# A change to a kernel

A Trainium2 kernel in raw Bass. Each change is traced through the code before it is run; then its result is given, and at the end why.

## The inputs

From the reference program:

~~~python
D_MODEL = 1024
BATCH = 1
SEQ = 512
DEPTH = 2
ALPHA = (2 * DEPTH) ** 0.25
BETA = (8 * DEPTH) ** -0.25
LN_EPS = 1e-5
A_HEADS = 8
A_HEAD_DIM = 64
IDX_HEADS = 8
IDX_DIM = 64
TOPK_MAX = 256
Q_BLOCK = 128
G_HEADS = 4
G_DK = 128
G_DV = 128
G_RANK = 16
G_TAU = 16.0
G_CHUNK = 64
M_INNER = 2 * D_MODEL
M_HEADS = 4
M_DH = M_INNER // M_HEADS
M_CONV = 4
M_QKV_BLOCK = 4
M_CHUNK = 64
D_FF = 4 * D_MODEL
A_WIDTH = A_HEADS * A_HEAD_DIM
G_WIDTH = G_HEADS * G_DV
EVEN_SPLITS = (A_HEADS * A_HEAD_DIM, A_HEAD_DIM, A_HEAD_DIM,
               IDX_HEADS * IDX_DIM, IDX_DIM, IDX_HEADS,
               G_HEADS * G_DK, G_HEADS * G_DK, G_HEADS * G_DV, G_HEADS * G_DV, G_RANK)
EVEN_COLS = sum(EVEN_SPLITS)
kernel_name = "hybrid_dsa_gla_mlstm_deepnorm"
_drawn_inputs = setup_inputs
def setup_inputs(seed: int = 0) -> dict:
    key = jax.random.key(seed)
    ks = iter(jax.random.split(key, 32))
    def nrm(shape, scale):
        return jax.random.normal(next(ks), shape, jnp.float32) * scale
    NE = (DEPTH + 1) // 2
    NO = DEPTH // 2
    nblk = M_INNER // M_QKV_BLOCK
    f_bias = jnp.linspace(3.0, 6.0, M_HEADS, dtype=jnp.float32)[None, :] + nrm((NO, M_HEADS), 0.01)
    i_bias = nrm((NO, M_HEADS), 0.1)
    return {
        "x": nrm((BATCH, SEQ, D_MODEL), 1.0),
        "ev_w_in": nrm((NE, D_MODEL, EVEN_COLS), D_MODEL ** -0.5),
        "ev_g_w2": nrm((NE, G_RANK, G_HEADS * G_DK), G_RANK ** -0.5),
        "ev_g_b2": nrm((NE, G_HEADS * G_DK), 0.1),
        "ev_g_norm": 1.0 + nrm((NE, G_HEADS, G_DV), 0.02),
        "ev_w_out": nrm((NE, A_WIDTH + G_WIDTH, D_MODEL), (A_WIDTH + G_WIDTH) ** -0.5 * BETA),
        "od_w_in": nrm((NO, D_MODEL, 2 * M_INNER), D_MODEL ** -0.5),
        "od_conv_w": nrm((NO, M_CONV, M_INNER), M_CONV ** -0.5),
        "od_conv_b": nrm((NO, M_INNER), 0.02),
        "od_w_q": nrm((NO, nblk, M_QKV_BLOCK, M_QKV_BLOCK), M_QKV_BLOCK ** -0.5),
        "od_w_k": nrm((NO, nblk, M_QKV_BLOCK, M_QKV_BLOCK), M_QKV_BLOCK ** -0.5),
        "od_w_v": nrm((NO, nblk, M_QKV_BLOCK, M_QKV_BLOCK), M_QKV_BLOCK ** -0.5),
        "od_w_gate": nrm((NO, 3 * M_INNER, 2 * M_HEADS), (3 * M_INNER) ** -0.5),
        "od_b_gate": jnp.concatenate([i_bias, f_bias], axis=-1),
        "od_skip": 1.0 + nrm((NO, M_INNER), 0.02),
        "od_norm": 1.0 + nrm((NO, M_HEADS, M_DH), 0.02),
        "od_w_out": nrm((NO, M_INNER, D_MODEL), M_INNER ** -0.5 * BETA),
        "ln1_g": 1.0 + nrm((DEPTH, D_MODEL), 0.02),
        "ln1_b": nrm((DEPTH, D_MODEL), 0.02),
        "ln2_g": 1.0 + nrm((DEPTH, D_MODEL), 0.02),
        "ln2_b": nrm((DEPTH, D_MODEL), 0.02),
        "mlp_w1": nrm((DEPTH, D_MODEL, D_FF), D_MODEL ** -0.5),
        "mlp_w2": nrm((DEPTH, D_FF, D_MODEL), D_FF ** -0.5 * BETA),
    }
def setup_inputs(seed=0):
    import zlib
    import numpy as np
    out = dict(_drawn_inputs(seed))
    spreads = {}
    factors = {'ev_g_w2': 3.042,
     'ev_g_b2': 7.019,
     'ev_g_norm': 8.0,
     'od_conv_b': 4.598,
     'od_skip': 8.0,
     'od_norm': 8.0}
    for name, (base, spread) in spreads.items():
        noise = np.random.default_rng([zlib.crc32(name.encode()), seed]).standard_normal(out[name].shape)
        drawn = base * np.exp(spread * noise) if base else spread * noise
        out[name] = __import__('jax').numpy.asarray(drawn.astype(out[name].dtype))
    for name, factor in factors.items():
        out[name] = (out[name] * factor).astype(out[name].dtype)
    return out
~~~

## The kernel

This version passes the check below. Parts that the changes do not touch are left out, as marked.

~~~python
from contextlib import ExitStack
import concourse.bass as bass
from concourse import mybir
F32 = mybir.dt.float32
F32R = mybir.dt.float32r
U32 = mybir.dt.uint32
ALU = mybir.AluOpType
ACT = mybir.ActivationFunctionType
AX = mybir.AxisListType
P = 128
SLOTS = 8
WIDE = 512
# ... lines 13 to 15 left out
A_HEADS, A_DIM, TOPK = 8, 64, 128
G_HEADS, G_DIM, G_RANK, G_TAU = 4, 128, 16, 16.0
M_HEADS, M_CONV, M_BLK = 4, 4, 4
def hybrid_trunk(nc, x, ev_w_in, ev_g_w2, ev_g_b2, ev_g_norm, ev_w_out, od_w_in, od_conv_w, od_conv_b,
                 od_w_q, od_w_k, od_w_v, od_w_gate, od_b_gate, od_skip, od_norm, od_w_out,
                 ln1_g, ln1_b, ln2_g, ln2_b, mlp_w1, mlp_w2, out):
    _, S, D = x.shape
    T = S // P
    KD = D // P
    DEPTH = ln1_g.shape[0]
    ALPHA = (2 * DEPTH) ** 0.25
    FF = mlp_w1.shape[2]
    CH = FF // WIDE
    INNER = od_w_out.shape[1]
    DH = INNER // M_HEADS
    CT = DH // P
# ... lines 32 to 45 left out
    LAPS = [column_lap(w_in, IQ, 512), small_lap, column_lap(w_in, AQ, 512), column_lap(w_in, GQ, 512),
            column_lap(w_in, GK, 512), column_lap(w_in, GV, 512), column_lap(w_in, GR, 512),
            column_lap(ev_w_out[0], 0, WIDE), column_lap(ev_w_out[0], WIDE, WIDE)]
    L_IQ, L_SMALL, L_AQ, L_GQ, L_GK, L_GV, L_GR, L_WO = range(8)
# ... lines 50 to 59 left out
    L_XM = len(LAPS)
# ... lines 61 to 73 left out
    def sem(name):
        return top.enter_context(nc.semaphore(name))
    def sbuf(scope, name, shape, dt=F32):
        return scope.enter_context(nc.sbuf_tensor(name, shape, dt))
    with top:
        resid = sbuf(top, "resid", [P, T, D])
# ... lines 80 to 82 left out
        x_space = sbuf(top, "x_space", [P, 2 * KD, S])
# ... lines 84 to 89 left out
        ps = top.enter_context(nc.psum_tensor("ps", [P, 8, WIDE], F32))
# ... lines 91 to 100 left out
        act_step = sem("act_step")
        pool_step = sem("pool_step")
# ... lines 103 to 105 left out
        def stepper(eng, name, semaphore):
            def step(ins):
                n_step[name] += 1
                ins.then_inc(semaphore, 1)
                eng.wait_ge(semaphore, n_step[name])
            return step
# ... lines 112 to 116 left out
        def load_lap(sp, lap, ks=range(SLOTS)):
# ... lines 118 to 132 left out
        def round_lap(act, lap, ks=range(SLOTS)):
            if not isinstance(lap, int) or lap < N_LAPS:
                for k in ks:
                    round_tile(act, lap, k, WIDTHS.get(lap, WIDE) if isinstance(lap, int) else WIDE)
        def split_lap(dve, lap, ks=range(SLOTS)):
            if not isinstance(lap, int) or lap < N_LAPS:
                for k in ks:
                    split_tile(dve, lap, k, WIDTHS.get(lap, WIDE) if isinstance(lap, int) else WIDE)
# ... lines 141 to 201 left out
        def bank_as_tiles(b):
            return ps[:, b, :].rearrange("p (k q) -> p k q", k=4)
# ... lines 204 to 220 left out
        HEAD_KS, TAIL_KS = range(0, 1), range(1, SLOTS)
# ... lines 222 to 237 left out
        def norm_store(sp, space):
            for t in range(T):
                wait_norm(sp, space, t)
                sp.dma_start(out[0, t * P:(t + 1) * P, :], resid[:, t, :]).then_inc(out_stored, 16)
            sp.wait_ge(out_stored, 16 * T)
        def norm_dve(dve, space, lap, adds, final=False):
# ... lines 244 to 259 left out
            def scale(t):
# ... lines 261 to 263 left out
                ins = dve.tensor_scalar(resid[:, t, :], resid[:, t, :], mv[:, t, 0:1], rstd[:, t:t + 1],
                                        ALU.subtract, ALU.mult)
                if t < T - 1:
                    ins.then_inc(norm_scaled, 1)
                else:
# ... lines 269 to 271 left out
                    dve.tensor_tensor(resid[:, t, :], resid[:, t, :], b_all[:], ALU.add).then_inc(norm_last, 1)
# ... lines 273 to 282 left out
        def norm_pool(pool, space):
# ... lines 284 to 286 left out
            for t in range(T - 1):
                pool.wait_ge(norm_scaled, i * (T - 1) + t + 1)
                step(pool.tensor_tensor(resid[:, t, :], resid[:, t, :], g_all[:], ALU.mult))
                pool.tensor_tensor(resid[:, t, :], resid[:, t, :], b_all[:], ALU.add).then_inc(norm_y, 1)
        def norm_act(act, space, lap, final=False):
            i, mv, rstd = space[0], space[6], space[7]
            def root(t):
                act.wait_ge(norm_var, i * T + t + 1)
                act.activation(rstd[:, t:t + 1], mv[:, t, 1:2], ACT.Sqrt, bias=eps[:, 0:1]).then_inc(norm_std, 1)
# ... lines 296 to 304 left out
            if not final:
                round_lap(act, lap + 1, HEAD_KS)
            turned(T - 1)
        def norm_pe(pe, space, t):
            wait_norm(pe, space, t)
            transpose_pe(pe, resid, t)
        even = ExitStack()
# ... lines 312 to 323 stand in the diff
                step = stepper(pool, "pool", pool_step)
                step(pool.memset(ident[:], 0.0))
# ... lines 326 to 329 left out
                step(pool.memset(tri_tau[:], 1.0 / G_TAU))
                step(pool.affine_select(out=tri_tau[:], in_=tri_tau[:], compare_op=ALU.is_ge, fill=0.0, base=0,
# ... lines 332 to 342 left out
                step(pool.affine_select(out=level_mask[:, 7, :], in_=level_mask[:, 7, :], compare_op=ALU.not_equal,
                                        fill=1.0, base=0, pattern=[[-1, P]], channel_multiplier=1))
# ... lines 345 to 352 stand in the diff
                act.wait_ge(g_w2_zero, 1)
                act.dma_start(g_w2[0:G_RANK, :], ev_g_w2[0]).then_inc(params, 16)
# ... lines 355 to 368 stand in the diff
        gkT = sbuf(gla_in, "gkT", [P, G_HEADS, S])
        gv = sbuf(gla_in, "gv", [P, T, WIDE])
        gr = sbuf(gla_in, "gr", [P, T, WIDE])
        misc = sbuf(gla_in, "misc", [P, S])
        iwT, lrT = misc[64:72, :], misc[96:P, :]
        cat = sbuf(gla_in, "cat", [P, T, D])
        dsa_in = ExitStack()
# ... lines 376 to 381 stand in the diff
        ikT = sbuf(idx, "ikT", [P, S])
        iw = sbuf(idx, "iw", [P, T, 8])
        avT_all = sbuf(idx, "avT", [P, S])
# ... lines 385 to 401 stand in the diff
                for lap in range(L_IQ + 1, L_GR + 3):
                    load_lap(sp, lap)
            @block.tensor
            def _(pe):
                pe.wait_ge(xp_lo, n_xp[0])
                lap_T(pe, L_IQ, full_banks(0))
                lap_T(pe, L_SMALL, [(ps[:, 4, :], 0, P), (ps[0:96 + G_RANK, 5, :], P, 96 + G_RANK)])
                pe.wait_ge(proj_out, O_IQ)
                lap_T(pe, L_AQ, full_banks(0))
                pe.wait_ge(proj_out, O_SMALL)
                for t in range(T):
                    pe.transpose(ps[:, 6, 8 * t:8 * t + 8], iwT[:, t * P:(t + 1) * P], ident[64:72, 64:72])
                for t in range(T):
                    mm = pe.transpose(ps[:, 6, 64 + 64 * t:128 + 64 * t], avT[:, t * P:(t + 1) * P],
                                      ident[64:P, 64:P])
                mm.then_inc(small_turned, 1)
                pe.wait_ge(keys_doubled, 32)
                pe.wait_ge(proj_out, O_TURNED)
                for u, (b, h) in enumerate(ITEMS):
                    if u >= 4:
                        pe.wait_ge(relu_done, u - 3)
# ... lines 423 to 440 stand in the diff
                    act.activation(dst, src, ACT.Copy, scale=scale).then_inc(proj_out, 1)
# ... lines 442 to 447 stand in the diff
                round_lap(act, L_AQ)
                act.wait_ge(w_used, lap_done(L_SMALL))
# ... lines 450 to 454 left out
                act.wait_ge(proj_out, O_SMALL)
# ... lines 456 to 463 left out
                for u, (b, h) in enumerate(ITEMS):
                    act.wait_ge(logits_done, u + 1)
                    if u >= 4:
# ... lines 467 to 473 stand in the diff
                act.wait_ge(w_used, lap_done(L_GK))
                copy_banks(gkT, 4)
                round_lap(act, L_GR)
                act.wait_ge(w_used, lap_done(L_GV))
                copy_banks(gv, 0)
                round_lap(act, L_WO)
# ... lines 480 to 496 stand in the diff
                dve.wait_ge(proj_out, O_TURNED)
                for u, (b, h) in enumerate(ITEMS):
                    n = (b + 1) * P
                    dve.wait_ge(relu_done, u + 1)
                    if h == 0:
                        ins = dve.tensor_scalar(score[:, b - 1, 0:n], relu_buf[:, u % 4, 0:n], iw[:, b, 0:1], None,
                                                ALU.mult)
                    else:
                        dve.wait_ge(score_added, u)
                        ins = dve.scalar_tensor_tensor(out=score[:, b - 1, 0:n], in0=relu_buf[:, u % 4, 0:n],
# ... lines 507 to 512 stand in the diff
                    dve.wait_ge(causal_done, b)
                    for r in range(TOPK // 8):
                        src = score[:, b - 1, 0:n] if r == 0 else left[:, 0:n]
                        step(dve.max(best8[:], src))
                        step(dve.match_replace(out=left[:, 0:n], in_to_replace=best8[:], in_values=src, imm_value=NEG))
                        if tiles and r % 5 != 0:
                            split_tile(dve, *tiles.pop(0))
                    dve.tensor_scalar(key_mask[:, b, 0:n], left[:, 0:n], NEG / 3, MASKED, ALU.is_gt,
# ... lines 521 to 530 stand in the diff
                def causal(ap, fill):
                    return pool.affine_select(out=ap, in_=ap, compare_op=ALU.is_ge, fill=fill, base=0,
# ... lines 533 to 535 left out
                for b in range(1, T):
                    pool.wait_ge(score_added, b * A_HEADS)
# ... lines 538 to 541 left out
        idx.close()
        mix = ExitStack()
        s_neg = sbuf(mix, "s_neg", [P, 2, S])
        prob = sbuf(mix, "prob", [P, 2, S])
        probT = sbuf(mix, "probT", [P, 2, S])
# ... lines 547 to 557 stand in the diff
        state = sbuf(mix, "state", [P, 2, 3, G_DIM])
        g_norm = sbuf(mix, "g_norm", [P, WIDE])
        g_stat = sbuf(mix, "g_stat", [P, T, 6])
        g_mv = sbuf(mix, "g_mv", [P, T, G_HEADS, 2])
# ... lines 562 to 579 stand in the diff
        STEPS = range(N_LEV + FIRST + 5)
        def item_at(step, ahead=0):
            i = step - FIRST_ITEM + ahead
            return i if 0 <= i < len(QH) else None
        def level_at(step, ahead=0):
            n = step - FIRST + ahead
            return n if 0 <= n < N_LEV else None
        def head_after(step, steps):
            h, lev = divmod(step - FIRST - steps, LEV)
            return h if lev == LEV - 1 and 0 <= h < G_HEADS else None
        def blocks_of(ap, half):
            return ap.rearrange("p (b j) -> p b j", j=2 * half)
        with nc.Block() as block:
            @block.sync
            def _(sp):
                sp.dma_start(g_norm[:], ev_g_norm[0:1].rearrange("o h d -> o (h d)").broadcast_to([P, WIDE])
                             ).then_inc(g_norm_landed, 16)
            @block.tensor
            def _(pe):
# ... lines 599 to 605 left out
                def turn(i):
# ... lines 607 to 610 left out
                    for kt in range(b + 1):
                        mm = pe.transpose(ps[:, 2, kt * P:(kt + 1) * P], prob[:, i % 2, kt * P:(kt + 1) * P], ident[:])
                    mm.then_inc(pt_done, 1)
                def values(i):
# ... lines 615 to 618 left out
                    for kt in range(b + 1):
                        mm = pe.matmul(ps[:, 3, h * A_DIM:(h + 1) * A_DIM], probT[:, i % 2, kt * P:(kt + 1) * P],
                                       av[:, kt, :], start=(kt == 0), stop=(kt == b))
                    mm.then_inc(pv_done, 1)
# ... lines 623 to 636 stand in the diff
                        pe.wait_ge(s_ready, 3 * h)
                    for c in range(T - 1):
                        mm = pe.transpose(ps[:, 6, c * P:(c + 1) * P], k_end[:, c * P:(c + 1) * P], ident[:])
                    mm.then_inc(kend_turned, 1)
                def contributions(h):
                    pe.wait_ge(kend_out, h + 1)
                    for c in range(T - 1):
                        cs, hs = slice(c * P, (c + 1) * P), slice(h * P, (h + 1) * P)
                        mm = pe.matmul(ps[:, 6, cs], k_endT[:, cs], gv[:, c, hs], start=True, stop=True)
                    mm.then_inc(su_mm, 1)
# ... lines 647 to 660 stand in the diff
                    if item_at(i) is not None:
                        scores(item_at(i))
                    if item_at(i, -1) is not None:
# ... lines 664 to 676 stand in the diff
                        contributions(head_after(i, 2))
                    if head_after(i, 3) is not None:
# ... lines 679 to 682 left out
            def _(act):
                step = stepper(act, "act", act_step)
                def exponential(i):
# ... lines 686 to 690 left out
                    act.activation(prob[:, i % 2, 0:n], s_neg[:, i % 2, 0:n], ACT.Exp, scale=-1.0,
                                   bias=min_neg[:, i:i + 1], accum_out=row_sum[:, i:i + 1]).then_inc(exp_done, 1)
                def copy_pt(i):
# ... lines 694 to 697 left out
                    act.activation(probT[:, i % 2, 0:n], ps[:, 2, 0:n], ACT.Copy).then_inc(pt_out, 1)
                def exp_level(n):
                    lev = n % LEV
                    act.wait_ge(diff_ready, n + 1)
                    if lev < 7:
# ... lines 703 to 705 left out
                        act.activation(e[:, :, :half], d[:, :, :half], ACT.Exp, scale=-1.0).then_inc(expd_ready, 1)
                    else:
                        act.activation(expd[:, n % 4, :], diff[:, n % 4, :], ACT.Exp, scale=-1.0).then_inc(expd_ready, 1)
                def copy_keys(h):
# ... lines 710 to 712 left out
                    act.activation(k_endT[:], ps[:, 6, 0:3 * P], ACT.Copy).then_inc(kend_out, 1)
                for i in STEPS:
                    if item_at(i) is not None:
# ... lines 716 to 728 stand in the diff
                        copy_keys(head_after(i, 1))
                act.wait_ge(var_ready, G_HEADS)
# ... lines 731 to 743 stand in the diff
                    if n >= 2:
                        pool.wait_ge(lev_mm, n - 1)
                    if lev == 1 and h >= 1:
                        pool.wait_ge(kend_turned, h)
# ... lines 748 to 760 stand in the diff
                def mask(i):
                    b, h = QH[i]
# ... lines 763 to 766 left out
                    dve.tensor_tensor_reduce(out=s_neg[:, i % 2, 0:n], in0=ps[:, i % 2, 0:n], in1=key_mask[:, b, 0:n],
                                             scale=-A_DIM ** -0.5, scalar=3.0e38, op0=ALU.add, op1=ALU.min,
                                             accum_out=min_neg[:, i:i + 1]).then_inc(s_masked, 1)
                def normalise(b):
                    dve.wait_ge(pv_done, (b + 1) * A_HEADS)
                    hs = slice(b * A_HEADS, (b + 1) * A_HEADS)
                    step(dve.reciprocal(row_inv[:, hs], row_sum[:, hs]))
                    dve.tensor_tensor(cat[:, b, 0:A_HEADS * A_DIM].rearrange("p (h d) -> p h d", h=A_HEADS),
                                      ps[:, 3, :].rearrange("p (h d) -> p h d", h=A_HEADS),
                                      row_inv[:, hs].unsqueeze(2).broadcast_to([P, A_HEADS, A_DIM]),
# ... lines 777 to 783 stand in the diff
                    b = blocks_of(bcum[:, h, :], half)
                    dve.tensor_tensor(blocks_of(diff[:, n % 4, :], half), b,
                                      b[:, :, ref:ref + 1].broadcast_to([P, S // (2 * half), 2 * half]),
                                      ALU.subtract).then_inc(diff_ready, 1)
                def keep(n):
                    h, lev = divmod(n, LEV)
                    dve.wait_ge(lev_mm, n + 1)
                    if lev == 0 and h >= 2:
                        dve.wait_ge(o_mm, h - 1)
                    if n == 0:
# ... lines 794 to 802 stand in the diff
                    if h >= 2:
                        dve.wait_ge(o_mm, h - 1)
                    for c in range(T - 1):
                        if c == 0:
                            ins = dve.tensor_copy(state[:, h % 2, 0, :], ps[:, 6, 0:P])
                        else:
                            dve.wait_ge(s_ready, h * 3 + c)
                            ins = dve.scalar_tensor_tensor(out=state[:, h % 2, c, :], in0=state[:, h % 2, c - 1, :],
                                                           scalar=ebcum[:, h, (c + 1) * P - 1:(c + 1) * P],
                                                           in1=ps[:, 6, c * P:(c + 1) * P], op0=ALU.mult, op1=ALU.add)
                        ins.then_inc(s_ready, 1)
                def norm_head(h):
                    dve.wait_ge(o_mm, h + 1)
                    for c in range(T):
                        ins = dve.bn_stats(g_stat[:, c, :], ps[:, 7, c * P:(c + 1) * P])
                    step(ins)
                    for c in range(T):
                        ins = dve.bn_aggr(g_mv[:, c, h, :], g_stat[:, c, :])
                    ins.then_inc(var_ready, 1)
                    dve.wait_ge(var_ready, h + 1)
                    dve.wait_ge(sg_ready, T)
                    for c in range(T):
                        hs = slice(h * P, (h + 1) * P)
# ... lines 826 to 843 stand in the diff
                        normalise(item_at(i, -2) // A_HEADS)
# ... lines 845 to 848 left out
                dve.wait_ge(o_gated, T * G_HEADS)
                dve.wait_ge(std_ready, 1)
                step(dve.reciprocal(g_std[:], g_std[:]))
                for c in range(T):
                    o = cat[:, c, WIDE:].rearrange("p (h d) -> p h d", h=G_HEADS)
                    ins = dve.tensor_tensor(o, o, g_std[:, c, :].unsqueeze(2).broadcast_to([P, G_HEADS, G_DIM]), ALU.mult)
# ... lines 855 to 1017 left out
        NC = INNER // P
# ... lines 1019 to 1057 left out
        val = sbuf(odd, "val", [P, T, INNER])
# ... lines 1059 to 1070 left out
        bd_ready, v_mm, v_out, gates_mm, gate_out = (sem("bd_ready"), sem("v_mm"), sem("v_out"), sem("gates_mm"),
                                                     sem("gate_out"))
        PAD = M_CONV - 1
        with nc.Block() as block:
# ... lines 1075 to 1080 left out
            def _(pool):
# ... lines 1082 to 1090 left out
                for ct in range(NC):
                    if ct >= 2:
                        pool.wait_ge(v_mm, ct - 1)
                    pool.tensor_tensor(bd_v[:, ct % 2, :].rearrange("p (j e) -> p j e", e=M_BLK), bd_mask[:],
                                       blk[:, 2, ct, :].unsqueeze(1).broadcast_to([P, P // M_BLK, M_BLK]),
                                       ALU.mult).then_inc(bd_ready, 1)
            @block.tensor
            def _(pe):
                def from_group(g):
                    for j in range(CT):
                        ct = g * CT + j
                        pe.wait_ge(bd_ready, ct + 1)
                        if ct >= 3:
                            pe.wait_ge(v_out, ct - 2)
                        for t in range(T):
                            mm = pe.matmul(ps[:, 4 + ct % 3, t * P:(t + 1) * P],
                                           xm[:, g % 2, j, PAD + t * P:PAD + (t + 1) * P], bd_v[:, ct % 2, :],
                                           start=True, stop=True)
                        mm.then_inc(v_mm, 1)
# ... lines 1110 to 1112 left out
                    for j in range(CT):
                        ct = g * CT + j
                        pe.wait_ge(xc_ready, ct + 1)
                        mm = pe.matmul(ps[0:36, 7, :], g_mat[:, 0, ct, :], xcT[:, ct, :], start=False,
                                       stop=(ct == NC - 1))
                    mm.then_inc(gates_mm, 1)
# ... lines 1119 to 1125 left out
                pe.wait_ge(xm_out, CT * M_HEADS)
                from_group(M_HEADS - 1)
            @block.scalar
            def _(act):
                def silu(ct):
                    act.wait_ge(conv_done, ct + 1)
                    act.activation(xcT[:, ct, :], conv[:, ct % 2, :], ACT.Silu).then_inc(xc_ready, 1)
                round_lap(act, L_XM, TAIL_KS)
                for g in range(M_HEADS):
                    round_lap(act, L_XM + g + 1)
                    act.wait_ge(w_used, lap_done(L_XM + g))
# ... lines 1137 to 1142 left out
                    for j in range(CT):
                        act.activation(xm[:, g % 2, j, PAD:], ps[:, j, :], ACT.Copy).then_inc(xm_out, 1)
                    for j in range(CT):
                        ct = g * CT + j
                        if ct >= 2:
                            act.wait_ge(xc_ready, ct - 1)
                        act.wait_ge(xm_out, ct + 1)
                        act.activation(conv[:, ct % 2, :], xm[:, g % 2, j, PAD:], ACT.Identity, bias=conv_b[:, ct:ct + 1],
                                       scale=conv_w[:, PAD, ct:ct + 1]).then_inc(conv0, 1)
                        if j >= 1:
                            silu(ct - 1)
                    silu(g * CT + CT - 1)
                act.wait_ge(gates_mm, M_HEADS)
                act.activation(gate_x[0:36, :], ps[0:36, 7, :], ACT.Copy).then_inc(gate_out, 1)
# ... lines 1157 to 1162 stand in the diff
                step(dve.tensor_tensor(qk_prod, blk[:, 0, :, :].unsqueeze(2).broadcast_to([P, NC, M_BLK, M_BLK]),
                                       k_rows.rearrange("p t (d e) -> p t d e", e=M_BLK), ALU.mult))
                step(dve.tensor_reduce(qk_blk[:], qk_prod, AX.X, ALU.add))
                for i in range(3):
                    step(dve.tensor_tensor(g_prod, blk[:, i, :, :].unsqueeze(2).broadcast_to([P, NC, 8, M_BLK]),
                                           g_rows[:, i, :, :].rearrange("p t (e g) -> p t g e", e=M_BLK), ALU.mult))
                    step(dve.tensor_reduce(g_fold[:, min(i, 1), :, :], g_prod, AX.X, ALU.add))
                    if i == 1:
# ... lines 1171 to 1185 stand in the diff
                                                           scalar=conv_w[:, tap, ct:ct + 1], in1=conv[:, ct % 2, :],
                                                           op0=ALU.mult, op1=ALU.add)
# ... lines 1188 to 1196 stand in the diff
        neg_M = sbuf(odd, "neg_M", [4, S])
        above = sbuf(odd, "above", [P, P])
# ... lines 1199 to 1209 left out
        with nc.Block() as block:
# ... lines 1211 to 1221 left out
            def _(act):
# ... lines 1223 to 1227 left out
                act.activation(f_rows[32:36, 1, :], f_rows[32:36, 1, :], ACT.Ln, bias=1.0).then_inc(f_ready, 1)
                act.wait_ge(m_done, 1)
                act.activation(m_row[:], m_row[:], ACT.Exp, scale=-1.0).then_inc(em_ready, 1)
# ... lines 1231 to 1235 left out
            def _(dve):
# ... lines 1237 to 1242 left out
                dve.tensor_tensor(a_row[:], i_row[:], b_row[:], ALU.subtract).then_inc(a_ready, 1)
# ... lines 1244 to 1246 left out
                dve.tensor_scalar(neg_M[:], m_max[:], -1.0, None, ALU.mult).then_inc(m_done, 1)
# ... lines 1248 to 1251 left out
            def _(pe):
# ... lines 1253 to 1257 left out
                for t in range(T):
                    mm = pe.transpose(ps[:, 0, (T + t) * 4:(T + t) * 4 + 4], m_row[:, t * P:(t + 1) * P],
                                      ident[0:4, 0:4])
                mm.then_inc(cols_done, 1)
# ... lines 1262 to 1497 left out
    shape = tuple(inputs["x"].shape)
# ... lines 1499 to 1502 left out
~~~

## The check

Each version is built for the chip and then run in the instruction-level simulator with its race detector on. The run must end, and the outputs must be finite and agree with the reference within bounds. A version can fail by a data race, a semaphore race, a deadlock, NaN or inf, wrong values, a read of memory that it has not written, or a refusal by the build. The simulator fills memory that was never written with NaN and refuses most reads of bytes that still belong to an earlier tile. The race detector takes semaphore waits and drains, with what follows from them, as order. Queue order serves between TensorE's matmuls and transposes, except in the row-tile case below; on another engine it does not order a compute instruction's write after an earlier compute instruction's read, whatever the distance. It also counts as data races, when nothing orders them, two engines on one PSUM bank and 32-partition quadrant, reads included; two matmuls from different row tiles of one tiling mode into one bank and quadrant; and two Pool instructions in which different Q7 cores both read or both write the same 16 partitions, the cores being counted from each operand's start partition. A wait on an engine's compute instruction covers its earlier compute instructions. Most reads of SBUF or PSUM bytes last written under another tensor's name are refused, padding included.

## Change 1, to the kernel above

~~~diff
--- before.py
+++ after.py
@@ -312,12 +312,13 @@
         level_mask = sbuf(even, "level_mask", [P, 8, P])
         tri_tau = sbuf(even, "tri_tau", [P, P])
         g_w2 = sbuf(even, "g_w2", [P, WIDE])[96:P, :]
-        x_landed, params, g_w2_zero = sem("x_landed"), sem("params"), sem("g_w2_zero")
+        x_landed = [sem(f"x_landed{t}") for t in range(T)]
+        params, g_w2_zero = sem("params"), sem("g_w2_zero")
         with nc.Block() as block:
             @block.sync
             def _(sp):
                 for t in range(T):
-                    sp.dma_start(resid[:, t, :], x[0, t * P:(t + 1) * P, :]).then_inc(x_landed, 16)
+                    sp.dma_start(resid[:, t, :], x[0, t * P:(t + 1) * P, :]).then_inc(x_landed[t], 16)
                 load_lap(sp, 0)
             @block.gpsimd
             def _(pool):
@@ -345,8 +346,8 @@
             @block.tensor
             def _(pe):
                 pe.wait_ge(consts, 1)
-                pe.wait_ge(x_landed, 16 * T)
                 for t in range(T):
+                    pe.wait_ge(x_landed[t], 16)
                     transpose_pe(pe, resid, t)
             @block.scalar
             def _(act):
@@ -355,14 +356,13 @@
                 act.dma_start(g_w2[G_RANK:G_RANK + 1, :], ev_g_b2[0:1, :]).then_inc(params, 16)
                 for t in range(T):
                     transpose_act(act, 0, t)
-                    act.mul(resid[:, t, :], resid[:, t, :], ALPHA)
-                round_lap(act, 0)
+                round_lap(act, L_IQ, HEAD_KS)
             @block.vector
             def _(dve):
                 dve.memset(g_w2, 0.0).then_inc(g_w2_zero, 1)
                 for t in range(T):
                     transpose_dve(dve, 0, t)
-                split_lap(dve, 0)
+                split_lap(dve, L_IQ, HEAD_KS)
         n_xp[0] = 8
         gla_in = ExitStack()
         gqT = sbuf(gla_in, "gqT", [P, G_HEADS, S])
@@ -376,6 +376,7 @@
         aqT = sbuf(dsa_in, "aqT", [P, 4, S])
         akT = sbuf(dsa_in, "akT", [P, S])
         av = sbuf(dsa_in, "av", [P, T, A_DIM])
+        bcum = sbuf(dsa_in, "bcum", [P, G_HEADS, S])
         key_mask = sbuf(dsa_in, "key_mask", [P, T, S])
         idx = ExitStack()
         iqT = sbuf(idx, "iqT", [P, 4, S])
@@ -385,17 +386,18 @@
         avT = avT_all[64:P, :]
         relu_buf = sbuf(idx, "relu_buf", [P, 4, S])
         score = sbuf(idx, "score", [P, 3, S])
-        left = sbuf(idx, "left", [P, S])
+        left = iqT[:, 0, :]
         best8 = sbuf(idx, "best8", [P, 8])
         proj_out = sem("proj_out")
         small_turned = sem("small_turned")
         keys_doubled = sem("keys_doubled")
         logits_done, relu_done, score_added = sem("logits_done"), sem("relu_done"), sem("score_added")
         lr_ones, gate_mm, ln_done, loga_done = sem("lr_ones"), sem("gate_mm"), sem("ln_done"), sem("loga_done")
+        cum_done, b_ready = sem("cum_done"), sem("b_ready")
         causal_done, chosen, mask_ready = sem("causal_done"), sem("chosen"), sem("mask_ready")
         ITEMS = [(b, h) for b in range(1, T) for h in range(A_HEADS)]
         O_IQ, O_SMALL, O_TURNED, O_AQ, O_GQ, O_GK, O_GV, O_GR = 4, 8, 10, 14, 18, 22, 26, 30
-        loga = x_space[:, 0:T, :]
+        loga = relu_buf[:]
         with nc.Block() as block:
             @block.sync
             def _(sp):
@@ -423,18 +425,24 @@
                     r = slice(64 * (h % 2), 64 * (h % 2) + 64)
                     pe.matmul(ps[:, 4 + u % 4, 0:(b + 1) * P], iqT[r, h // 2, b * P:(b + 1) * P],
                               ikT[r, 0:(b + 1) * P], start=True, stop=True).then_inc(logits_done, 1)
+                pe.wait_ge(params, 32)
+                pe.wait_ge(relu_done, len(ITEMS))
+                for c in range(T):
+                    pe.matmul(ps[:, 4 + c, :], lrT[:, c * P:(c + 1) * P], g_w2, start=True, stop=True).then_inc(gate_mm, 1)
                 pe.wait_ge(proj_out, O_AQ)
                 lap_T(pe, L_GQ, full_banks(0))
-                pe.wait_ge(relu_done, len(ITEMS))
+                pe.wait_ge(loga_done, T)
+                for h in range(G_HEADS):
+                    for c in range(T):
+                        mm = pe.matmul(ps[:, 4 + h, c * P:(c + 1) * P], loga[:, c, h * P:(h + 1) * P],
+                                       tri_tau[:], start=True, stop=True)
+                    mm.then_inc(cum_done, 1)
+                pe.wait_ge(b_ready, G_HEADS)
                 lap_T(pe, L_GK, full_banks(4))
                 pe.wait_ge(proj_out, O_GQ)
                 lap_N(pe, L_GV, 0)
                 pe.wait_ge(proj_out, O_GK)
                 lap_N(pe, L_GR, 4)
-                pe.wait_ge(params, 32)
-                pe.wait_ge(proj_out, O_GV)
-                for c in range(T):
-                    pe.matmul(ps[:, c, :], lrT[:, c * P:(c + 1) * P], g_w2, start=True, stop=True).then_inc(gate_mm, 1)
             @block.scalar
             def _(act):
                 def copy_out(dst, src, scale=1.0):
@@ -442,6 +450,9 @@
                 def copy_banks(dst, bank0, scale=1.0):
                     for j in range(4):
                         copy_out(dst[:, j, :], ps[:, bank0 + j, :], scale)
+                round_lap(act, L_IQ, TAIL_KS)
+                for t in range(T):
+                    act.mul(resid[:, t, :], resid[:, t, :], ALPHA)
                 round_lap(act, L_SMALL)
                 act.wait_ge(w_used, lap_done(L_IQ))
                 copy_banks(iqT, 0)
@@ -467,7 +478,18 @@
                         act.wait_ge(score_added, u - 3)
                     act.activation(relu_buf[:, u % 4, 0:(b + 1) * P], ps[:, 4 + u % 4, 0:(b + 1) * P], ACT.Relu,
                                    scale=A_DIM ** -0.5).then_inc(relu_done, 1)
+                step = stepper(act, "act", act_step)
+                act.wait_ge(score_added, len(ITEMS))
+                for c in range(T):
+                    act.wait_ge(gate_mm, c + 1)
+                    ins = act.activation(loga[:, c, :], ps[:, 4 + c, :], ACT.Abs)
+                step(ins)
+                step(act.activation(loga, loga, ACT.Exp, scale=-1.0))
+                act.activation(loga, loga, ACT.Ln, bias=1.0).then_inc(ln_done, 1)
                 round_lap(act, L_GK)
+                for h in range(G_HEADS):
+                    act.wait_ge(cum_done, h + 1)
+                    act.activation(bcum[:, h, :], ps[:, 4 + h, :], ACT.Copy).then_inc(b_ready, 1)
                 act.wait_ge(w_used, lap_done(L_GQ))
                 copy_banks(gqT, 0, G_DIM ** -0.5)
                 round_lap(act, L_GV)
@@ -480,17 +502,11 @@
                 act.wait_ge(w_used, lap_done(L_GR))
                 for t in range(T):
                     act.activation(gr[:, t, :], ps[:, 4 + t, :], ACT.Silu).then_inc(proj_out, 1)
-                step = stepper(act, "act", act_step)
-                for c in range(T):
-                    act.wait_ge(gate_mm, c + 1)
-                    ins = act.activation(loga[:, c, :], ps[:, c, :], ACT.Abs)
-                step(ins)
-                step(act.activation(loga, loga, ACT.Exp, scale=-1.0))
-                act.activation(loga, loga, ACT.Ln, bias=1.0).then_inc(ln_done, 1)
             @block.vector
             def _(dve):
                 step = stepper(dve, "dve", dve_step)
                 dve.memset(lrT, 1.0).then_inc(lr_ones, 1)
+                split_lap(dve, L_IQ, TAIL_KS)
                 split_lap(dve, L_SMALL)
                 split_lap(dve, L_AQ)
                 split_lap(dve, L_GQ)
@@ -507,6 +523,10 @@
                                                        scalar=iw[:, b, h:h + 1], in1=score[:, b - 1, 0:n],
                                                        op0=ALU.mult, op1=ALU.add)
                     ins.then_inc(score_added, 1)
+                dve.wait_ge(ln_done, 1)
+                for c in range(T):
+                    dve.scalar_tensor_tensor(out=loga[:, c, :], in0=ps[:, 4 + c, :], scalar=0.0, in1=loga[:, c, :],
+                                             op0=ALU.min, op1=ALU.subtract).then_inc(loga_done, 1)
                 tiles = [(lap, k) for lap in range(L_GK, L_WO + 1) for k in range(SLOTS)]
                 for b in range(1, T):
                     n = (b + 1) * P
@@ -521,10 +541,6 @@
                                       ALU.mult).then_inc(chosen, 1)
                 for lap, k in tiles:
                     split_tile(dve, lap, k)
-                dve.wait_ge(ln_done, 1)
-                for c in range(T):
-                    dve.scalar_tensor_tensor(out=loga[:, c, :], in0=ps[:, c, :], scalar=0.0, in1=loga[:, c, :],
-                                             op0=ALU.min, op1=ALU.subtract).then_inc(loga_done, 1)
             @block.gpsimd
             def _(pool):
                 step = stepper(pool, "pool", pool_step)
@@ -547,11 +563,12 @@
         min_neg = sbuf(mix, "min_neg", [P, T * A_HEADS])
         row_sum = sbuf(mix, "row_sum", [P, T * A_HEADS])
         row_inv = sbuf(mix, "row_inv", [P, T * A_HEADS])
-        bcum = x_space[:, 4:8, :]
-        ebcum = x_space[:, 8:12, :]
-        diff = sbuf(mix, "diff", [P, 4, S])
+        q_exp = x_space[:, 0:4, :]
+        ebcum = x_space[:, 4:8, :]
+        diff = x_space[:, 8:12, :]
         expd = diff
-        q_lev, k_lev = x_space[:, 12:14, :], x_space[:, 14:16, :]
+        k_lev = x_space[:, 12:14, :]
+        q_lev = x_space[:, 14:15, :].rearrange("p o (n q) -> p (o n) q", n=2)
         k_end = k_lev[:, (8 - 1) % 2, :]
         k_endT = sbuf(mix, "k_endT", [P, 3 * P])
         attT = sbuf(mix, "attT", [P, 2, S])
@@ -562,18 +579,17 @@
         g_std = sbuf(mix, "g_std", [P, T, G_HEADS])
         s_done, s_masked, exp_done = sem("s_done"), sem("s_masked"), sem("exp_done")
         pt_done, pt_out, pv_done, o_out = sem("pt_done"), sem("pt_out"), sem("pv_done"), sem("o_out")
-        cum_done, b_ready, eb_ready, qe_ready = sem("cum_done"), sem("b_ready"), sem("eb_ready"), sem("qe_ready")
+        eb_ready, qe_ready = sem("eb_ready"), sem("qe_ready")
         diff_ready, expd_ready, lev_ready = sem("diff_ready"), sem("expd_ready"), sem("lev_ready")
         lev_mm, lev_kept = sem("lev_mm"), sem("lev_kept")
         kend_turned, kend_out = sem("kend_turned"), sem("kend_out")
         su_mm, s_ready, o_mm = sem("su_mm"), sem("s_ready"), sem("o_mm")
-        zeroed, sg_ready, o_gated, var_ready, std_ready = (sem("zeroed"), sem("sg_ready"), sem("o_gated"),
-                                                           sem("var_ready"), sem("std_ready"))
+        sg_ready, o_gated, var_ready, std_ready = sem("sg_ready"), sem("o_gated"), sem("var_ready"), sem("std_ready")
         g_norm_landed, attT_zero = sem("g_norm_landed"), sem("attT_zero")
         QH = [(b, h) for b in range(T) for h in range(A_HEADS)]
         LEV = 8
         N_LEV = G_HEADS * LEV
-        CUM, EXP_B, Q_EXP = 0, 1, 3
+        EXP_B, Q_EXP = 4, 6
         FIRST = 3
         FIRST_ITEM = 5
         AHEAD = 3
@@ -623,14 +639,15 @@
                 def level(n):
                     h, lev = divmod(n, LEV)
                     pe.wait_ge(lev_ready, n + 1)
-                    if n == 0:
-                        pe.wait_ge(b_ready, G_HEADS)
                     if n >= 2:
                         pe.wait_ge(lev_kept, n - 1)
                     for c in range(T):
-                        cs = slice(c * P, (c + 1) * P)
-                        kk, qq = (k_lev[:, n % 2, cs], q_lev[:, n % 2, cs]) if lev < 7 else (gkT[:, h, cs], gqT[:, h, cs])
-                        mm = pe.matmul(ps[:, 4 + n % 2, cs], kk, qq, start=True, stop=True)
+                        cs, us = slice(c * P, (c + 1) * P), slice(c * P // 2, (c + 1) * P // 2)
+                        if lev < 7:
+                            mm = pe.matmul(ps[:, 4 + n % 2, us], k_lev[:, n % 2, cs], q_lev[:, n % 2, us],
+                                           start=True, stop=True)
+                        else:
+                            mm = pe.matmul(ps[:, 4 + n % 2, cs], gkT[:, h, cs], gqT[:, h, cs], start=True, stop=True)
                     mm.then_inc(lev_mm, 1)
                 def turn_keys(h):
                     if h >= 1:
@@ -647,14 +664,14 @@
                 def outputs(h):
                     pe.wait_ge(lev_kept, (h + 1) * LEV)
                     pe.wait_ge(s_ready, 3 * (h + 1))
-                    pe.wait_ge(qe_ready, G_HEADS)
+                    pe.wait_ge(qe_ready, 1)
                     if h >= 1:
                         pe.wait_ge(o_gated, T * h)
                     for c in range(T):
                         cs, hs = slice(c * P, (c + 1) * P), slice(h * P, (h + 1) * P)
                         mm = pe.matmul(ps[:, 7, cs], attT[:, h % 2, cs], gv[:, c, hs], start=True, stop=(c == 0))
                         if c >= 1:
-                            mm = pe.matmul(ps[:, 7, cs], loga[:, h, cs], state[:, h % 2, c - 1, :], start=False,
+                            mm = pe.matmul(ps[:, 7, cs], q_exp[:, h, cs], state[:, h % 2, c - 1, :], start=False,
                                            stop=True)
                     mm.then_inc(o_mm, 1)
                 for i in STEPS:
@@ -664,13 +681,6 @@
                         turn(item_at(i, -1))
                     if item_at(i, -2) is not None:
                         values(item_at(i, -2))
-                    if i == CUM:
-                        pe.wait_ge(loga_done, T)
-                        for h in range(G_HEADS):
-                            for c in range(T):
-                                mm = pe.matmul(ps[:, 4 + h, c * P:(c + 1) * P], loga[:, c, h * P:(h + 1) * P],
-                                               tri_tau[:], start=True, stop=True)
-                            mm.then_inc(cum_done, 1)
                     if head_after(i, 1) is not None:
                         turn_keys(head_after(i, 1))
                     if head_after(i, 2) is not None:
@@ -716,13 +726,8 @@
                         exponential(item_at(i))
                     if item_at(i, -1) is not None:
                         copy_pt(item_at(i, -1))
-                    if i == CUM:
-                        for h in range(G_HEADS):
-                            act.wait_ge(cum_done, h + 1)
-                            act.activation(bcum[:, h, :], ps[:, 4 + h, :], ACT.Copy).then_inc(b_ready, 1)
                     if i == EXP_B:
-                        act.wait_ge(b_ready, G_HEADS)
-                        act.activation(ebcum, bcum, ACT.Exp).then_inc(eb_ready, 1)
+                        act.activation(ebcum, bcum[:], ACT.Exp).then_inc(eb_ready, 1)
                     if level_at(i, AHEAD - 1) is not None:
                         exp_level(level_at(i, AHEAD - 1))
                     if head_after(i, 1) is not None:
@@ -731,13 +736,8 @@
                 act.activation(g_std[:], g_mv[:, :, :, 1], ACT.Sqrt, bias=eps[:, 0:1]).then_inc(std_ready, 1)
             @block.gpsimd
             def _(pool):
-                pool.memset(q_lev, 0.0).then_inc(zeroed, 1)
-                pool.memset(k_lev, 0.0).then_inc(zeroed, 1)
-                pool.memset(attT[:], 0.0).then_inc(attT_zero, 1)
-                pool.wait_ge(g_norm_landed, 16)
-                for c in range(T):
-                    pool.tensor_tensor(gr[:, c, :], gr[:, c, :], g_norm[:], ALU.mult).then_inc(sg_ready, 1)
-                pool.wait_ge(zeroed, 2)
+                step = stepper(pool, "pool", pool_step)
+                step(pool.memset(k_lev, 0.0))
                 for n in range(N_LEV):
                     h, lev = divmod(n, LEV)
                     pool.wait_ge(expd_ready, n + 1)
@@ -748,13 +748,17 @@
                     if lev < 7:
                         half = 64 >> lev
                         e = blocks_of(expd[:, n % 4, :], half)
-                        pool.tensor_tensor(blocks_of(q_lev[:, n % 2, :], half)[:, :, half:],
+                        pool.tensor_tensor(q_lev[:, n % 2, :].rearrange("p (b j) -> p b j", j=half),
                                            blocks_of(gqT[:, h, :], half)[:, :, half:], e[:, :, half:], ALU.mult)
                         pool.tensor_tensor(blocks_of(k_lev[:, n % 2, :], half)[:, :, :half],
                                            blocks_of(gkT[:, h, :], half)[:, :, :half], e[:, :, :half],
                                            ALU.mult).then_inc(lev_ready, 1)
                     else:
                         pool.tensor_tensor(k_end, gkT[:, h, :], expd[:, n % 4, :], ALU.mult).then_inc(lev_ready, 1)
+                    if 2 <= n < 2 + T:
+                        c = n - 2
+                        pool.wait_ge(g_norm_landed, 16)
+                        pool.tensor_tensor(gr[:, c, :], gr[:, c, :], g_norm[:], ALU.mult).then_inc(sg_ready, 1)
             @block.vector
             def _(dve):
                 step = stepper(dve, "dve", dve_step)
@@ -777,7 +781,6 @@
                                       ALU.mult).then_inc(o_out, 1)
                 def make_diff(n):
                     h, lev = divmod(n, LEV)
-                    dve.wait_ge(b_ready, h + 1)
                     if n >= 4:
                         dve.wait_ge(lev_ready, n - 3)
                     half, ref = (64 >> lev, (64 >> lev) - 1) if lev < 7 else (64, 127)
@@ -794,9 +797,17 @@
                         dve.wait_ge(attT_zero, 1)
                     else:
                         dve.wait_ge(lev_kept, n)
-                    dve.copy_predicated(attT[:, h % 2, :].rearrange("p (c t) -> p c t", c=T),
-                                        level_mask[:, lev, :].bitcast(U32).unsqueeze(1).broadcast_to([P, T, P]),
-                                        ps[:, 4 + n % 2, :].rearrange("p (c t) -> p c t", c=T)).then_inc(lev_kept, 1)
+                    if lev < 7:
+                        half = 64 >> lev
+                        mask = blocks_of(level_mask[:, lev, :], half)[:, :, half:]
+                        kept = attT[:, h % 2, :].rearrange("p (c b j) -> p c b j", c=T, j=2 * half)[:, :, :, half:]
+                        made = ps[:, 4 + n % 2, 0:S // 2].rearrange("p (c b j) -> p c b j", c=T, j=half)
+                    else:
+                        mask = level_mask[:, lev, :]
+                        kept = attT[:, h % 2, :].rearrange("p (c t) -> p c t", c=T)
+                        made = ps[:, 4 + n % 2, :].rearrange("p (c t) -> p c t", c=T)
+                    dve.copy_predicated(kept, mask.bitcast(U32).unsqueeze(1).broadcast_to(kept.shape),
+                                        made).then_inc(lev_kept, 1)
                 def states(h):
                     dve.wait_ge(su_mm, h + 1)
                     dve.wait_ge(eb_ready, 1)
@@ -826,18 +837,18 @@
                         dve.scalar_tensor_tensor(out=cat[:, c, WIDE + h * P:WIDE + (h + 1) * P],
                                                  in0=ps[:, 7, c * P:(c + 1) * P], scalar=g_mv[:, c, h, 0:1],
                                                  in1=gr[:, c, hs], op0=ALU.subtract, op1=ALU.mult).then_inc(o_gated, 1)
+                dve.memset(attT[:], 0.0).then_inc(attT_zero, 1)
                 for i in STEPS:
                     if item_at(i) is not None:
                         mask(item_at(i))
-                    if i == CUM:
+                    if i == 0:
                         for n in range(AHEAD):
                             make_diff(n)
                     if level_at(i, AHEAD) is not None and i >= FIRST:
                         make_diff(level_at(i, AHEAD))
                     if i == Q_EXP:
-                        dve.wait_ge(cum_done, G_HEADS)
                         dve.wait_ge(eb_ready, 1)
-                        dve.tensor_tensor(loga, gqT[:], ebcum, ALU.mult).then_inc(qe_ready, G_HEADS)
+                        dve.tensor_tensor(q_exp, gqT[:], ebcum, ALU.mult).then_inc(qe_ready, 1)
                     if level_at(i) is not None:
                         keep(level_at(i))
                     if item_at(i, -2) is not None and item_at(i, -2) % A_HEADS == A_HEADS - 1:
@@ -1157,6 +1168,10 @@
             @block.vector
             def _(dve):
                 step = stepper(dve, "dve", dve_step)
+                def values_out(ct):
+                    dve.wait_ge(v_mm, ct + 1)
+                    dve.tensor_copy(val[:, :, ct * P:(ct + 1) * P], bank_as_tiles(4 + ct % 3)).then_inc(v_out, 1)
+                split_lap(dve, L_XM, TAIL_KS)
                 dve.wait_ge(od_params, 16 * N_PARAMS)
                 dve.wait_ge(od_zero, 2)
                 qk_prod = g_prod[:, :, 0:M_BLK, :]
@@ -1171,15 +1186,12 @@
                         step(dve.tensor_tensor(g_fold[:, 0, :, :], g_fold[:, 0, :, :], g_fold[:, 1, :, :], ALU.add))
                 dve.tensor_copy(g_mat[:, :, :, 0:4], g_fold[:, :, :, 0:4]).then_inc(fold_done, 1)
                 dve.tensor_copy(g_mat[:, :, :, 32:36], g_fold[:, :, :, 4:8]).then_inc(fold_done, 1)
-                def values_out(g):
-                    for ct in range(g * CT, (g + 1) * CT):
-                        dve.wait_ge(v_mm, ct + 1)
-                        dve.tensor_copy(val[:, :, ct * P:(ct + 1) * P], bank_as_tiles(4 + ct % 3)).then_inc(v_out, 1)
-                split_lap(dve, L_XM, TAIL_KS)
                 for g in range(M_HEADS):
                     split_lap(dve, L_XM + g + 1)
                     for j in range(CT):
                         ct = g * CT + j
+                        if g >= 1:
+                            values_out(ct - CT)
                         dve.wait_ge(conv0, ct + 1)
                         for tap in range(PAD):
                             ins = dve.scalar_tensor_tensor(out=conv[:, ct % 2, :], in0=xm[:, g % 2, j, tap:tap + S],
@@ -1188,9 +1200,8 @@
                             if tap < PAD - 1:
                                 step(ins)
                         ins.then_inc(conv_done, 1)
-                    if g >= 1:
-                        values_out(g - 1)
-                values_out(M_HEADS - 1)
+                for ct in range(NC - CT, NC):
+                    values_out(ct)
         pre.close()
         rows = ExitStack()
         a_col = sbuf(odd, "a_col", [P, 2, T, M_HEADS])
~~~

### Trace

1. Hunks in order.
   - `x_landed` becomes T semaphores, and PE waits one per `t`.
   - `act.mul(resid…)` and tiles 1–7 of lap `L_IQ` move to the second block.
   - `bcum` becomes its own tensor in `dsa_in`, `left` becomes `iqT[:, 0, :]`, and `loga` becomes `relu_buf[:]`.
   - Gate and cumulative matmuls move into the second block, on banks 4–7, with `gate_mm`, `ln_done`, `loga_done`, `cum_done`, `b_ready`.
   - `q_exp`, `ebcum`, `diff`, `k_lev` and a compact `q_lev` are laid on `x_space`.
   - Level matmuls below 7 write 64 columns per chunk, and `copy_predicated` takes upper halves.
   - The `attT` memset goes to DVE, and the `gr` multiply sits inside the Pool loop at n=2..5.
   - `values_out` is interleaved with the conv loop.

2. Input loads. Each `x_landed[t]` receives one increment of 16 and is met at 16, so no partial completion of another load can satisfy it. PE has met all four before the first block ends. `act.mul` runs in the next block, after the PE transposes of the unscaled rows. Each row is still scaled exactly once, before the norm.

3. Lap 0. Rounding order on ACT is k=0 in block one, then k=1..7, then `L_SMALL`; DVE's order is the same. SP still issues `load_lap(sp, 0)` and then laps from 1. Slot waits inside `round_tile` and `split_tile` are left out, but the tile order and counts do not change.

4. Can `left` overwrite query data still being read? DVE passes `relu_done` 24 before any top-k work. Each relu follows `logits_done` u+1, so PE has finished reading `iqT`. The r=0 trip reads `score` and writes `left[:, 0:n]`, and later trips read only those columns, under the tensor name `iqT`. Closed.

5. `loga` on `relu_buf`. ACT waits `score_added` 24, so DVE has read every relu slot, and the relu writes themselves finished before those reads. All four 512-column rows are then written by Abs. `step(ins)` covers the four, Exp is stepped, and Ln raises `ln_done`. DVE waits `ln_done` and writes in place; PE waits `loga_done` 4.

6. Banks 4–7. Logits use `4 + u % 4`; the gate matmuls wait `relu_done` 24, so ACT has left all four. The gate operands start at partition 96 with K=32, while logits use rows 0 or 64. TensorE queue order does not serve between matmuls from different row tiles of one tiling mode into one bank and quadrant; whatever the modes here, the semaphore orders the two. ACT reads bank 4+c after `gate_mm` c+1; DVE reads it only after `ln_done`. The cumulative matmuls wait `loga_done` 4. ACT copies bank 4+h after `cum_done` h+1 while PE writes the next bank. `lap_T(pe, L_GK, full_banks(4))` waits `b_ready` 4. No two engines meet on one bank.

7. Could this chain hang? PE runs items, gate, GQ, cumulative, GK. ACT runs items, the log chain, rounds GK, copies `bcum`, then waits GQ's lap. DVE splits GQ before the items and writes `loga` before any GK split, so PE's wait on `loga_done` needs no GK tile. The GQ rounding and AQ copies lie in omitted lines before the items; after the items the only printed rounding starts at GK, and AQ's count 14 precedes GQ's 18. Rounding GK before GQ's lap is awaited was already the order. No cycle is seen.

8. `params` is waited at its full 32 before the gate. `lrT` was copied before `O_SMALL`, which PE waited earlier. Removing the `O_GV` wait is harmless because the gate no longer touches banks 0–3.

9. Space. Former mix: 4096·3 + 384 + 8192 + 1536 + 4096 + 3072 + 2048 + 288 = 31904 bytes. New idx plus `bcum`: 8192 + 2048 + 128 + 2048 + 8192 + 6144 + 32 + 8192 = 34976. Growth over that phase's old peak is 3072 bytes. The total cannot be formed, since the weight buffers are left out. The mix phase itself ends at the same size as before: `bcum` and `diff` are each 8192 bytes.

10. `x_space` layout: `q_exp` rows 0–3, `ebcum` 4–7, `diff` 8–11, `k_lev` 12–13, `q_lev` row 14 as [P,2,256]. They are disjoint. `diff` is produced by DVE from `bcum`, complete since the previous block, so the dropped `b_ready` wait is covered. The last readers of the old x data were PE laps of the earlier block.

11. Compact queries. For lev 0 (half 64), `q_lev` views as [P,4,64], against `gqT` blocks [P,4,64]. For lev 3 (half 8) both are [P,32,8]; for lev 6 both are [P,256,1]. All 256 columns are written each time. Chunk c's 64 upper queries sit at `c * P // 2`. `kept` at lev 3 is [P,4,8,8], `made` splits 256 as 4·8·8, and the mask is [P,8,8], broadcast over T. Lev 6 gives [P,4,64,1] for all. At lev 7 the full bank is written and read. Masked pairs have their query in the upper half, so the omitted columns carry no selected entry.

12. Stale `k_lev` columns: `step(pool.memset(k_lev, 0.0))` initialises both buffers, and later leftovers are finite and unselected. Reuse of either buffer waits `lev_mm` n-1; n=9 additionally waits `kend_turned` 1. Both Pool writes of a level start at partition 0, and `lev_ready` on the second covers the first.

13. `attT`: DVE memsets it with `attT_zero`, and `keep(0)` waits 1. Later keeps chain on `lev_kept`. `outputs` waits `lev_kept`, so the zeros precede PE reads.

14. Exponentials. ACT raises `eb_ready` at step 4; DVE waits at step 6 and raises `qe_ready` once, matching `pe.wait_ge(qe_ready, 1)`. ACT needs nothing from DVE's step 6 before step 4; diffs 0–2 exist from step 0. `sg_ready` reaches 4 at Pool n=5, while `norm_head(0)` follows level 7, so it is reachable.

15. `values_out`. At g=1, j=0 DVE waits `v_mm` 1 before conv 4. Must PE reach group 0's values first? The old code drained them only after all of group 1's convs, and PE's ct=3 needs `v_out` 1. So the passing order must run lap 1 before blocking in `from_group(0)`; the calls are in omitted lines. With that order, group 0's `v_mm` needs `xm`, `bd_v` and drained banks, but not group 1's convs. The last four, 12..15, drain after the loop, and ct=15 waits `v_out` 13, which comes from `values_out(12)`. ACT's `silu` waits are delayed but not circular.

16. Weighing. No certain fault appears, nor a possible race in the printed lines. Remaining risks are the unseen space total and PE's omitted call order. The riskiest new access is the in-place gate work on `relu_buf` and banks 4–7. On `relu_buf`, `act.wait_ge(score_added, len(ITEMS))` orders the Abs writes after DVE's reads; on banks 4–7, `pe.wait_ge(loga_done, T)` orders the cumulative matmuls after the gate reads, and `pe.wait_ge(b_ready, G_HEADS)` orders the GK matmuls after ACT's copies. The version is expected to pass.

Verdict before the run: it passes the check (chance of passing: 86 in 100).

### Result

The version passed the check.

## Why change 1 passed

A near version read memory that it had not written, or went out of bounds:

~~~text
RuntimeError: Attempt to read data for sbuf tensor x_space (id: 9) accessed memory that's potentially conflicting with
  - xT_lo (line 77, 
~~~

From that version to this one:

~~~diff
--- before.py
+++ after.py
@@ -737,4 +737,6 @@
             @block.gpsimd
             def _(pool):
+                step = stepper(pool, "pool", pool_step)
+                step(pool.memset(k_lev, 0.0))
                 for n in range(N_LEV):
                     h, lev = divmod(n, LEV)
~~~

The easiest place to break was `k_lev = x_space[:, 12:14, :]`. Below level 7, Pool writes only the lower part of each block, `blocks_of(k_lev[:, n % 2, :], half)[:, :, :half]`. At level 0 that is 256 of a buffer's 512 columns. PE then reads every column, `k_lev[:, n % 2, cs]` for four chunks of 128. Only the memset covers the other 256 columns before those reads.

`step(pool.memset(k_lev, 0.0))` writes both buffers, 1024 columns, under the name `x_space`. `step` waits for it before the first multiply, and `lev_ready` on the second multiply carries it to PE.

The near version differs only by the `step` definition and this memset. Its message reports a read of `x_space` that meets bytes of `xT_lo`. The message is cut short and names no instruction; the likely reader is PE's level matmul at `n == 0`. The deciding rule is the check's: most reads of SBUF or PSUM bytes last written under another tensor's name are refused.

`q_lev` needs no memset. Its compact view is 256 columns per buffer, and Pool's first multiply writes all 256 at each level below 7, before PE reads them. At level 7 PE takes `gkT` and `gqT` instead.

On a chip. No chip run of this version is shown, and a pass in the simulator leaves that open.

The trace in hindsight. Step 12 decided it: `step(pool.memset(k_lev, 0.0))` "initialises both buffers". The near run confirms that need, although the step did not name the old owner `xT_lo`; step 11 gives the full write of the compact queries.

Step 9 is false in "Growth over that phase's old peak is 3072 bytes". The idx phase held 28832 bytes before (26784 plus 2048 for `left`), so it grew by 6144; 3072 is 34976 minus the old mix total of 31904. Step 1 is false in "Gate and cumulative matmuls move into the second block" as far as the gate goes: the gate matmuls already stood at the end of that block, on banks 0–3, and moved earlier within it to banks 4–7; only the cumulative matmuls came from the later block.

Steps 3, 7, 8 and 15 rested partly on left-out lines: the slot waits, the GQ rounding, the `lrT` copy and PE's call order. The pass settles these doubts and the space doubt for the build and the simulator only.

To carry over. When scratch moves onto a region last written under another tensor's name, compare the columns written with the columns read at each use; if the writes are partial and the reads whole, look for a full, ordered initialisation under the new name.
